# A change to a kernel

A Trainium2 kernel in Tile. Each change is traced through the code before it is run; then its result is given, and at the end why.

## The inputs

From the reference program:

~~~python
D_MODEL = 1024
BATCH = 1
SEQ = 1024
DEPTH = 1
DEC_BATCH = 8
DEC_SEQ = 8
PAST_LEN = 2048
PAGE_SIZE = 128
HEAD_DIM = 64
N_HEADS_A = 12
DILATED_BRANCHES = ((128, 1), (512, 4), (2048, 16))
WIN_MAX = 2048
Q_BLOCK = 128
N_BUCKETS = 32
BUCKET_MAX_DIST = 2048
N_HEADS_B = 4
DK_B = 32
DV_B = 64
GATE_RANK = 16
GATE_NORM = 16.0
GLA_CHUNK = 16
WIDTH_A = N_HEADS_A * HEAD_DIM
WIDTH_BK = N_HEADS_B * DK_B
WIDTH_BV = N_HEADS_B * DV_B
MIX_WIDTH = WIDTH_A + WIDTH_BV
PROJ_SPLITS = (WIDTH_A, WIDTH_A, WIDTH_A, WIDTH_BK, WIDTH_BK, WIDTH_BV, WIDTH_BV, GATE_RANK)
PROJ_WIDTH = sum(PROJ_SPLITS)
D_FF = 2816
EPS = 1e-6
kernel_name = 'hybrid_dilated_gla_macaron_step'
_drawn_inputs = setup_inputs
def setup_inputs(seed: int = 0) -> dict:
    key = jax.random.key(seed)
    ks = jax.random.split(key, 24)
    f32 = jnp.float32
    def nrm(k, shape, scale):
        return jax.random.normal(k, shape, f32) * scale
    w_buf = min(WIN_MAX, PAST_LEN)
    return {
        'x_prompt': nrm(ks[0], (BATCH, SEQ, D_MODEL), 1.0),
        'x_sample': nrm(ks[1], (DEC_BATCH, DEC_SEQ, D_MODEL), 1.0),
        'cache_win_k': nrm(ks[2], (DEPTH, DEC_BATCH, w_buf, N_HEADS_A, HEAD_DIM), 1.0),
        'cache_win_v': nrm(ks[3], (DEPTH, DEC_BATCH, w_buf, N_HEADS_A, HEAD_DIM), 1.0),
        'state_gla': nrm(ks[4], (DEPTH, DEC_BATCH, N_HEADS_B, DK_B, DV_B), 0.5),
        'ffn1_norm': 1.0 + nrm(ks[5], (DEPTH, D_MODEL), 0.02),
        'ffn1_w1': nrm(ks[6], (DEPTH, D_MODEL, D_FF), D_MODEL ** -0.5),
        'ffn1_w3': nrm(ks[7], (DEPTH, D_MODEL, D_FF), D_MODEL ** -0.5),
        'ffn1_w2': nrm(ks[8], (DEPTH, D_FF, D_MODEL), D_FF ** -0.5),
        'mix_norm': 1.0 + nrm(ks[9], (DEPTH, D_MODEL), 0.02),
        'w_in': nrm(ks[10], (DEPTH, D_MODEL, PROJ_WIDTH), D_MODEL ** -0.5),
        'q_norm': 1.0 + nrm(ks[11], (DEPTH, HEAD_DIM), 0.02),
        'k_norm': 1.0 + nrm(ks[12], (DEPTH, HEAD_DIM), 0.02),
        'rel_bias': nrm(ks[13], (N_BUCKETS, N_HEADS_A), 0.2),
        'w_gk2': nrm(ks[14], (DEPTH, GATE_RANK, WIDTH_BK), GATE_RANK ** -0.5),
        'b_gk': nrm(ks[15], (DEPTH, WIDTH_BK), 0.1),
        'gla_norm': 1.0 + nrm(ks[16], (DEPTH, DV_B), 0.02),
        'w_out': nrm(ks[17], (DEPTH, MIX_WIDTH, D_MODEL), MIX_WIDTH ** -0.5),
        'ffn2_norm': 1.0 + nrm(ks[18], (DEPTH, D_MODEL), 0.02),
        'ffn2_w1': nrm(ks[19], (DEPTH, D_MODEL, D_FF), D_MODEL ** -0.5),
        'ffn2_w3': nrm(ks[20], (DEPTH, D_MODEL, D_FF), D_MODEL ** -0.5),
        'ffn2_w2': nrm(ks[21], (DEPTH, D_FF, D_MODEL), D_FF ** -0.5),
    }
def setup_inputs(seed=0):
    import zlib
    import numpy as np
    out = dict(_drawn_inputs(seed))
    spreads = {}
    factors = {'ffn1_norm': 4.793,
     'q_norm': 37.404,
     'k_norm': 9.77,
     'rel_bias': 11.008,
     'gla_norm': 47.508,
     'ffn2_norm': 7.607}
    for name, (base, spread) in spreads.items():
        noise = np.random.default_rng([zlib.crc32(name.encode()), seed]).standard_normal(out[name].shape)
        drawn = base * np.exp(spread * noise) if base else spread * noise
        out[name] = __import__('jax').numpy.asarray(drawn.astype(out[name].dtype))
    for name, factor in factors.items():
        out[name] = (out[name] * factor).astype(out[name].dtype)
    return out
~~~

## The kernel

This version passes the check below. Parts that the changes do not touch are left out, as marked.

~~~python
import math
from contextlib import ExitStack
import numpy as np
import concourse.bass as bass
import concourse.tile as tile
from concourse import mybir
F32 = mybir.dt.float32
F32R = mybir.dt.float32r
AF = mybir.ActivationFunctionType
ALU = mybir.AluOpType
PSUM = bass.MemoryType.PSUM
DRAM = bass.MemoryType.DRAM
P = 128
NT = 1088
NP = 1024
CH = ((0, 364), (364, 362), (726, 362))
CA = ((0, 384), (384, 384), (768, 320))
NF = 22
GROUPS = ((0, 2), (2, 2), (4, 3), (7, 3), (10, 3), (13, 3), (16, 3), (19, 3))
EPS = 1e-6
COPY = "aaad"
BIG = 3.0e38
NKEY = 1288
NPC = 4
PC = 322
GW = 1152
C = 72
ORDER = (
# ... lines 29 to 49 left out
LOG_EXP = "natural_log_exp_and_others"
# ... lines 51 to 73 left out
class _Weights:
    def __init__(self, k, pool, units, el="pool"):
        self.k, self.pool, self.units, self.el = k, pool, units, el
        self.raw, self.hl = {}, {}
    def load(self, j, k=0, nk=8):
        if j < len(self.units):
            if k == 0:
                self.raw[j] = self.pool.tile(list(self.units[j].shape), F32, tag="raw", name="raw", bufs=2)
            self.k.nc.sync.dma_start(out=self.raw[j][:, k : k + nk], in_=self.units[j][:, k : k + nk])
    def prep(self, j, k=0, nk=8):
        if j < len(self.units):
            if k == 0:
                w = self.units[j].shape[2]
                self.hl[j] = self.pool.tile([P, 2, 8, w], F32R, tag="hl", name="hl", bufs=2)
            for q in range(k, k + nk, 4):
                s = slice(q, min(q + 4, k + nk))
                self.k.split(self.raw[j][:, s], self.hl[j][:, 0, s], self.hl[j][:, 1, s], el=self.el)
    def start(self):
        self.load(0)
        self.load(1)
        self.prep(0)
    def take(self, j):
        return self.hl.pop(j)
    def ahead(self, j):
        self.prep(j + 1)
        self.load(j + 2)
class _Kernel:
    def __init__(self, nc, tc, a):
        self.nc, self.tc, self.a = nc, tc, a
        self.mm = nc.tensor.matmul
    def split(self, x, hi, lo, eh="act", el="pool"):
        nc = self.nc
        if eh == "act":
            nc.scalar.copy(hi, x)
        else:
            nc.vector.tensor_copy(hi, x)
        e = nc.gpsimd if el == "pool" else nc.vector
        e.tensor_tensor(out=lo, in0=x, in1=hi.bitcast(F32), op=ALU.subtract)
    def rsqrt(self, v, y, t):
        nc = self.nc
        nc.vector.tensor_scalar(out=v, in0=v, scalar1=EPS, scalar2=None, op0=ALU.add)
        nc.scalar.activation(y, v, AF.Ln)
        nc.scalar.activation(y, y, AF.Exp, scale=-0.5)
        nc.vector.tensor_tensor(out=t, in0=y, in1=y, op=ALU.mult)
        nc.vector.tensor_tensor(out=t, in0=t, in1=v, op=ALU.mult)
        nc.vector.tensor_scalar(out=t, in0=t, scalar1=-0.5, scalar2=1.5, op0=ALU.mult, op1=ALU.add)
        nc.vector.tensor_tensor(out=y, in0=y, in1=t, op=ALU.mult)
    def norm_part(self, pool, k, c, gain, first=False):
        nc = self.nc
        c0, n = CH[c]
        s = slice(c0, c0 + n)
        x = self.xT[:, k, s]
        g = gain[:, k : k + 1]
        nc.scalar.activation(self.hH[:, k, s], x, AF.Copy, scale=g)
        nc.vector.scalar_tensor_tensor(
            out=self.hL[:, k, s], in0=x, scalar=g, in1=self.hH[:, k, s].bitcast(F32), op0=ALU.mult, op1=ALU.subtract
        )
        if k == 0:
            nc.scalar.activation(self.acc[:, s], x, AF.Square)
            return
        if first:
            sq = pool.tile([P, 2, 364], F32, tag="g", name="nsq", bufs=10)[:, 0, :n]
        else:
            sq = pool.tile([P, 384], F32, tag="t1", name="nsq", bufs=2)[:, :n]
        if first and k in (1, 2, 4, 5, 7):
            nc.gpsimd.tensor_tensor(out=sq, in0=x, in1=x, op=ALU.mult)
        else:
            nc.scalar.activation(sq, x, AF.Square)
        e = nc.vector if first else nc.gpsimd
        e.tensor_tensor(out=self.acc[:, s], in0=self.acc[:, s], in1=sq, op=ALU.add)
    def rsqrt_wide(self, pool, p, y, n):
        nc = self.nc
        y = y[:, :n]
        v = pool.tile([P, 384], F32, tag="t1", name="nv", bufs=2)[:, :n]
        t = pool.tile([P, 384], F32, tag="t1", name="nt", bufs=2)[:, :n]
        nc.vector.tensor_scalar(out=v, in0=p[:, :n], scalar1=EPS, scalar2=None, op0=ALU.add)
        nc.scalar.activation(y, v, AF.Ln)
        nc.scalar.activation(y, y, AF.Exp, scale=-0.5)
        nc.scalar.activation(t, y, AF.Square)
        nc.vector.scalar_tensor_tensor(out=t, in0=t, scalar=-0.5, in1=v, op0=ALU.mult, op1=ALU.mult)
        nc.vector.scalar_tensor_tensor(out=y, in0=t, scalar=1.5, in1=y, op0=ALU.add, op1=ALU.mult)
    def norm_finish(self, pool, ps, chunks=range(3), preload=True):
        if 0 in chunks and preload:
            self.tc.keep_in_program_order(self.nc.scalar.preload_act_table_set(LOG_EXP))
        for c0, n in (CH[c] for c in chunks):
            p = ps.tile([P, 512], F32, tag="b", name="psn")
            y = self.rstd[:, c0 : c0 + n]
            self.mm(p[:, :n], lhsT=self.onesd, rhs=y, start=True, stop=True)
            self.rsqrt_wide(pool, p, y, n)
    def ffn(self, pool, ps, w, w0, w2, after, beside=iter(())):
# ... lines 164 to 166 left out
        def project(f, ci):
            c0, n = CH[ci]
            pp[f, ci] = []
            for half in range(2):
                p = ps.tile([P, 512], F32, tag="b", name="ps1")
                pp[f, ci].append(p)
                self.project(p, w.hl[w0 + f], c0, n, slice(128 * half, 128 * half + 128), P)
        def gate(f, ci):
            c0, n = CH[ci]
            p1, p3 = pp.pop((f, ci))
            t1 = pool.tile([P, 384], F32, tag="t1", name="t1", bufs=2)
            t3 = pool.tile([P, 384], F32, tag="t3", name="t3", bufs=2)
# ... lines 179 to 183 left out
            g = pool.tile([P, 2, 364], F32R, tag="g", name="g", bufs=10)
            gts[f, ci] = g
            self.split(t3[:, :n], g[:, 0, :n], g[:, 1, :n], el="dve")
        def one(f, ci):
            project(f, ci)
            gate(f, ci)
        raw2 = {}
        def load2(gi, d):
            f0, nf = GROUPS[gi]
            raw2[gi, d] = pool.tile([P, 3, 128], F32, tag="raw2", name="raw2", bufs=2)
            nc.sync.dma_start(out=raw2[gi, d][:, :nf], in_=w2[d, :, f0 : f0 + nf, :])
        def prep2(gi, d):
            nf = GROUPS[gi][1]
            raw = raw2.pop((gi, d))
            hl = pool.tile([P, 2, 3, 128], F32R, tag="hl2", name="hl2", bufs=3)
            self.split(raw[:, :nf], hl[:, 0, :nf], hl[:, 1, :nf], eh="dve", el="dve")
            w2t[gi, d] = hl
        def two(gi):
            f0, nf = GROUPS[gi]
            last = gi == len(GROUPS) - 1
            for d in range(8):
# ... lines 205 to 209 left out
                for ci, (c0, n) in enumerate(CH):
                    p = ps.tile([P, 512], F32, tag="b", name="ps2")
                    i = 0
                    for j in range(nf):
                        g = gts[f0 + j, ci]
                        for wt, gp in ((0, 0), (0, 1), (1, 0)):
                            self.mm(
                                p[:, :n], lhsT=hl[:, wt, j, :], rhs=g[:, gp, :n], start=i == 0, stop=i == 3 * nf - 1
                            )
                            i += 1
                    xs = self.xT[:, d, c0 : c0 + n]
                    nc.vector.scalar_tensor_tensor(
                        out=xs, in0=p[:, :n], scalar=0.5, in1=xs, op0=ALU.mult, op1=ALU.add
# ... lines 223 to 256 left out
    def project(self, p, hl, h0, n, cs, m):
        i = 0
        for k in range(8):
            for wt, h in ((0, self.hH), (0, self.hL), (1, self.hH)):
                self.mm(p[:m, :n], lhsT=hl[:, wt, k, cs], rhs=h[:, k, h0 : h0 + n], start=i == 0, stop=i == 23)
                i += 1
    def inputs(self, pool, ps, w, G):
        nc, a = self.nc, self.a
        def chunks(j, width, use):
            for ci, (c0, n) in enumerate(CA):
                p = ps.tile([P, 512], F32, tag="b", name="psg")
                self.project(p, w.hl[j], c0, n, slice(0, width), width)
                use(ci, c0, n, p)
                if ci == 0:
                    w.ahead(j)
                yield 24 * 0.43 * n
            w.take(j)
        def columns(j, width, dst, scale=None, first=None):
            def use(ci, c0, n, p):
                if first is not None and ci == 0:
                    first()
                r = self.rstd[:width, c0 : c0 + n]
                flat = dst.rearrange("p c r -> p (c r)")
                parts = [(flat[:width, c0 : min(c0 + n, NP)], p[:width, : min(n, NP - c0)], r[:, : min(n, NP - c0)])]
                if c0 + n > NP:
                    o = NP - c0
                    parts.append(
                        (
                            dst[:width, 64:, :8],
# ... lines 286 to 296 left out
            return chunks(j, width, use)
        yield from columns(0, P, G["q"], scale=32.0**-0.5, first=lambda: self.norm_finish(pool, ps))
        yield from columns(1, P, G["k"])
        lr = G["b"]
        yield from columns(2, 16, lr)
        for j in range(3):
            c = slice(384 * j, 384 * j + 384)
            p = ps.tile([P, 512], F32, tag="b", name="psx")
# ... lines 305 to 316 left out
        def value(m):
            def use(ci, c0, n, p):
                z = pool.tile([P, 384], F32, tag="z", name="zv", bufs=4)
                nc.vector.tensor_tensor(out=z[:, :n], in0=p[:, :n], in1=self.rstd[:, c0 : c0 + n], op=ALU.mult)
                if later:
                    later.pop(0)()
                later.append(lambda: self.turn_values(pool, ps, z, m, ci))
            return use
        def query_key(j):
            def use(ci, c0, n, p):
                z = pool.tile([P, 384], F32, tag="z", name="z", bufs=4)
                nc.vector.tensor_tensor(out=z[:, :n], in0=p[:, :n], in1=self.rstd[:, c0 : c0 + n], op=ALU.mult)
                sq = pool.tile([P, 384], F32, tag="sq", name="sq", bufs=1)
                nc.scalar.activation(sq[:, :n], z[:, :n], AF.Square)
                hl = pool.tile([P, 2, 384], F32R, tag="hl", name="sqhl", bufs=2)
                self.split(sq[:, :n], hl[:, 0, :n], hl[:, 1, :n], eh="act", el="dve")
                if later:
                    later.pop(0)()
                later.append(lambda: self.finish_qk(pool, ps, z, hl, j, ci))
            return use
        def gate(m):
            def use(ci, c0, n, p):
                z = pool.tile([P, 384], F32, tag="z", name="zr", bufs=4)
# ... lines 340 to 360 left out
    def turn_values(self, pool, ps, z, m, ci):
# ... lines 362 to 364 left out
        p = ps.tile([P, 512], F32, tag="b", name="psv")
# ... lines 366 to 369 left out
        v = pool.tile([P, 3, 128], F32, tag="t1", name="v", bufs=2)
# ... lines 371 to 381 left out
    def finish_gate(self, z, m, ci):
        nc = self.nc
        nc.scalar.activation(z, z, AF.Silu)
        nc.scalar.dma_start(
            out=self.gsc[3 * ci : 3 * ci + 3, :, 7 + m].rearrange("t p r -> p t r"),
            in_=z.rearrange("p (t r) -> p t r", t=3),
        )
    def finish_qk(self, pool, ps, z, hl, j, ci):
        nc, a = self.nc, self.a
        c0, n = CA[ci]
        i, which = j // 2, j % 2
        p = ps.tile([P, 512], F32, tag="b", name="pss")
        for u in range(2):
            self.mm(p[:, :n], lhsT=self.e2r, rhs=hl[:, u, :n], start=u == 0, stop=u == 1)
        y = pool.tile([P, 384], F32, tag="y", name="y", bufs=1)[:, :n]
        t = pool.tile([P, 384], F32, tag="t1", name="nt", bufs=2)[:, :n]
# ... lines 398 to 412 left out
    def beside(self, pool, G):
        nc = self.nc
        with pool("skt") as kp:
            load = self.sample_keys(kp)
            yield from self.within(pool, G, load)
            with pool("sam") as sp, pool("psS", space=PSUM) as ps:
                for cost in self.sample(sp, ps, load):
                    yield None if cost is None else 1.5 * cost
    def within(self, pool, G, load):
        nc = self.nc
        with pool("gla") as gp, pool("psL", space=PSUM) as ps:
            for n in ("q", "k", "v0", "v1", "x", "b", "o1"):
                G[n] = gp.tile([P, C, 16], F32, tag="G" + n, name="G" + n)
                if n != "x":
                    nc.gpsimd.memset(G[n][:, 64:, 8:], 0.0)
            bo = gp.tile([P, 2, P], F32, tag="gt", name="bo", bufs=3)
            nc.sync.dma_start(out=bo, in_=self.a["bo"])
            self.bor = gp.tile([P, 2, P], F32R, tag="bor", name="bor")
# ... lines 431 to 437 left out
    def linear_within(self, pool, ps, G):
# ... lines 439 to 447 left out
        nc.gpsimd.memset(w, 1.0)
        nc.gpsimd.memset(w[:, :, 0:1], 0.0)
        nc.vector.tensor_tensor_scan(
            out=flat(b), data0=flat(w), data1=flat(x), initial=0.0, op0=ALU.mult, op1=ALU.add
        )
        O = (G["x"], G["o1"])
        items = []
        for d in range(16):
            for c0 in (0, 36) if d <= 8 else (0,):
                items.append((d, c0, 36 if d <= 8 else 72))
        def products(it):
            d, c0, nc_ = it
            m = 16 - d
            cs = slice(c0, c0 + nc_)
            n = nc_ * m
            S = pool.tile([P, 576], F32, tag="gs", name="gs", bufs=2)
            Sv = S[:, :n].rearrange("p (c r) -> p c r", r=m)
            nc.gpsimd.tensor_tensor(out=Sv, in0=q[:, cs, d:], in1=k[:, cs, :m], op=ALU.mult)
            if d:
                D = pool.tile([P, 576], F32, tag="gd", name="gd", bufs=2)
# ... lines 468 to 471 left out
            H = pool.tile([P, 2, 576], F32R, tag="gh", name="gh", bufs=2)
            self.split(S[:, :n], H[:, 0, :n], H[:, 1, :n], el="dve")
            return H
        def add(it, H):
# ... lines 476 to 478 left out
            for u in range(0, nc_, step):
                for i in range(2):
                    p = ps.tile([P, 512], F32, tag="L", name="psL", bufs=3)
                    n = step * m
                    for s in range(2):
                        self.mm(p[:, :n], lhsT=self.bor[:, i], rhs=H[:, s, u * m : u * m + n], start=s == 0, stop=s == 1)
                    pv = p[:, :n].rearrange("p (c r) -> p c r", r=m)
                    cs = slice(c0 + u, c0 + u + step)
                    vv = v[i][:, cs, :m]
                    ov = O[i][:, cs, d:]
                    if d == 0:
                        nc.vector.tensor_tensor(out=ov, in0=pv, in1=vv, op=ALU.mult)
                    else:
                        t = pool.tile([P, 512], F32, tag="gt", name="gt", bufs=3)
                        tv = t[:, :n].rearrange("p (c r) -> p c r", r=m)
                        nc.vector.tensor_tensor(out=tv, in0=pv, in1=vv, op=ALU.mult)
                        nc.gpsimd.tensor_tensor(out=ov, in0=ov, in1=tv, op=ALU.add)
        prev = None
        for it in items + [None]:
            H = products(it) if it is not None else None
# ... lines 499 to 507 left out
    def linear_states(self, pool, ps):
        nc, a = self.nc, self.a
        st = pool.tile([P, 9, 64], F32, tag="st", name="st", bufs=2)
        nc.gpsimd.memset(st[:, 0], 0.0)
        ms = pool.tile([P, 3, 36], F32, tag="gms", name="gms")
        qm = []
        for z in range(2):
            t = pool.tile([P, 8, 32], F32, tag="qm", name="qm", bufs=2)
            nc.gpsimd.memset(t, 0.0)
            qm.append(t)
        loaded = {}
        def load(T):
            g = pool.tile([P, 7, 128], F32, tag="g7", name="g7", bufs=2)
            nc.sync.dma_start(out=g, in_=self.gsc[T, :, :7])
            loaded[T] = g
        def chunks(t):
            return t.rearrange("p (j r) -> p j r", r=16)
        def prepare(T):
            g = loaded[T]
            b = chunks(g[:, 2])
            w = pool.tile([P, 2, 128], F32, tag="gw", name="gw", bufs=2)
            bl = pool.tile([P, 8], F32, tag="gbl", name="gbl", bufs=2)
            nc.vector.tensor_tensor(
                out=chunks(w[:, 0]), in0=b[:, :, 15:16].broadcast_to([P, 8, 16]), in1=b, op=ALU.subtract
            )
            nc.scalar.activation(w[:, 0], w[:, 0], AF.Exp, scale=1.0 / 16)
            nc.scalar.activation(w[:, 1], g[:, 2], AF.Exp, scale=1.0 / 16)
            nc.scalar.activation(bl, b[:, :, 15], AF.Exp, scale=1.0 / 16)
            kd = pool.tile([P, 128], F32, tag="kdT", name="kdT", bufs=2)
            nc.gpsimd.tensor_tensor(out=kd, in0=g[:, 1], in1=w[:, 0], op=ALU.mult)
            for u in range(2):
                nc.gpsimd.tensor_tensor(
                    out=qm[T % 2].rearrange("p (g u) c -> p g u c", u=2)[:, :, u, 16 * u : 16 * u + 16],
                    in0=g[:, 0].rearrange("p (g u r) -> p g u r", u=2, r=16)[:, :, u],
                    in1=w[:, 1].rearrange("p (g u r) -> p g u r", u=2, r=16)[:, :, u],
# ... lines 543 to 548 left out
        for T in range(9):
# ... lines 550 to 552 left out
            if T % 3 == 0:
                on = pool.tile([P, 3, 4, 64], F32, tag="on", name="on", bufs=1)
                gr = pool.tile([P, 3, 2, 128], F32, tag="gr", name="gr", bufs=1)
                nc.sync.dma_start(out=gr, in_=self.gsc[T : T + 3, :, 7:9].rearrange("t p i r -> p t i r"))
            if T == 7:
                sS = pool.tile([P, 64, 8], F32, tag="st", name="sS", bufs=2)
                nc.sync.dma_start(out=sS, in_=a["s0"])
            p = ps.tile([P, 512], F32, tag="T", name="psR", bufs=4)
            for j, src in enumerate((kdT, g[:, 3], g[:, 4])):
                nc.tensor.transpose(p[:, 128 * j : 128 * j + 128], src, self.ident)
            kd = pool.tile([P, 128], F32, tag="kd", name="kd", bufs=2)
            nc.scalar.copy(kd, p[:, :128])
            vx = []
            for u in range(2):
                vx.append(pool.tile([P, 2, 8, 64], F32, tag="vx", name="vx", bufs=3))
                if u == 0:
                    nc.vector.tensor_tensor(
                        out=vx[u],
                        in0=p[:, 128 + 128 * u : 256 + 128 * u]
                        .rearrange("p (h v) -> p h v", h=2)
                        .unsqueeze(2)
                        .broadcast_to([P, 2, 8, 64]),
                        in1=self.cmask.unsqueeze(1).unsqueeze(3).broadcast_to([P, 2, 8, 64]),
                        op=ALU.mult,
                    )
                else:
                    for j in range(8):
                        nc.scalar.activation(
                            vx[u][:, :, j],
                            p[:, 256:384].rearrange("p (h v) -> p h v", h=2),
                            AF.Copy,
# ... lines 584 to 588 left out
            p = ps.tile([P, 512], F32, tag="T", name="psD", bufs=4)
            for h in range(4):
                r = slice(32 * h, 32 * h + 32)
                self.mm(
                    p[r, :],
                    lhsT=kd[:, r],
                    rhs=vx[h // 2][:, h % 2].rearrange("p j v -> p (j v)"),
                    start=True,
                    stop=True,
                    tile_position=(0, 32 * h),
                )
            if T < 8:
                for j in range(8):
# ... lines 602 to 607 left out
                        op1=ALU.add,
                    )
                src = st[:, :8]
            else:
                fin = pool.tile([P, 64, 8], F32, tag="vx", name="fin", bufs=3)
                nc.vector.tensor_tensor(
                    out=fin, in0=sS, in1=bl.unsqueeze(1).broadcast_to([P, 64, 8]), op=ALU.mult
                )
                nc.vector.tensor_tensor(out=fin, in0=fin, in1=p.rearrange("p (j v) -> p v j", v=64), op=ALU.add)
                nc.sync.dma_start(out=a["glas"], in_=fin)
                src = sS.rearrange("p v j -> p j v")
            yield 1000
            sb = []
            for u in range(2):
                sb.append(pool.tile([P, 4, 4, 64], F32, tag="vx", name="sb", bufs=3))
                nc.gpsimd.tensor_tensor(
                    out=sb[u],
                    in0=src[:, 4 * u : 4 * u + 4].unsqueeze(2).broadcast_to([P, 4, 4, 64]),
                    in1=self.hmask.unsqueeze(1).unsqueeze(3).broadcast_to([P, 4, 4, 64]),
                    op=ALU.mult,
                )
            if T < 7:
                s2 = pool.tile([P, 9, 64], F32, tag="st", name="st", bufs=2)
                nc.gpsimd.tensor_copy(s2[:, 0], st[:, 8])
                st = s2
            elif T == 7:
                nc.sync.dma_start(out=a["glap"], in_=st[:, 8])
            yield 10
            p = ps.tile([P, 512], F32, tag="T", name="psE", bufs=4)
            for i in range(2):
                self.mm(p[:, 128 * i : 128 * i + 128], lhsT=g[:, 5 + i], rhs=self.ident, start=i == 0, stop=False)
            for u in range(2):
                for c in range(4):
                    j = 2 * c + u
                    self.mm(
                        p[32 * c : 32 * c + 32, :256],
                        lhsT=qm[T % 2][:, j],
                        rhs=sb[j // 4][:, j % 4].rearrange("p h v -> p (h v)"),
                        start=False,
                        stop=u == 1,
                        tile_position=(0, 32 * c),
                    )
            o2 = on[:, T % 3].rearrange("p h v -> p (h v)")
            nc.scalar.copy(o2, p[:, :256])
            sq = pool.tile([P, 4, 64], F32, tag="gsq", name="gsq", bufs=2)
            nc.scalar.activation(sq.rearrange("p h v -> p (h v)"), p[:, :256], AF.Square)
            nc.vector.tensor_reduce(out=ms[:, 0, 4 * T : 4 * T + 4], in_=sq, axis=mybir.AxisListType.X, op=ALU.add)
            yield 1600
            if T % 3 < 2:
                continue
            z = slice(4 * (T - 2), 4 * T + 4)
            nc.vector.tensor_scalar(out=ms[:, 0, z], in0=ms[:, 0, z], scalar1=1.0 / 64, scalar2=None, op0=ALU.mult)
            self.rsqrt(ms[:, 0, z], ms[:, 1, z], ms[:, 2, z])
            nc.vector.tensor_tensor(
                out=on.rearrange("p t h v -> p (t h) v"),
                in0=on.rearrange("p t h v -> p (t h) v"),
                in1=ms[:, 1, z].unsqueeze(2).broadcast_to([P, 12, 64]),
                op=ALU.mult,
            )
            yield 10
            for u in range(3):
                W = T - 2 + u
                p = ps.tile([P, 512], F32, tag="T", name="psF", bufs=4)
# ... lines 671 to 676 left out
                o = pool.tile([P, 2, 128], F32, tag="gob", name="gob", bufs=2)
# ... lines 678 to 686 left out
                if W < 8:
                    s = slice(128 * W, 128 * W + 128)
                    self.split(o, self.hH[:, 6:8, s], self.hL[:, 6:8, s])
                else:
# ... lines 691 to 694 left out
    def sample_keys(self, pool):
        self.kts = {}
        order = [(i, j) for i in range(6) for j in range(NPC)]
        def load():
            if order:
                i, j = order.pop(0)
                self.kts[i, j] = pool.tile([P, 8, PC + 6], F32, tag="kt", name="kt", bufs=3)
                self.nc.sync.dma_start(out=self.kts[i, j][:, :, :320], in_=self.a["kin"][i, j])
        return load
    def sample(self, pool, ps, loadk):
        nc, a = self.nc, self.a
        mask = pool.tile([P, 4], F32, tag="m4", name="m4")
        nc.sync.dma_start(out=mask, in_=a["m4"])
        sqs = []
        for z in range(2):
            t = pool.tile([P, 8, 32], F32, tag="sqs", name="sqs", bufs=2)
            nc.gpsimd.memset(t, 0.0)
            sqs.append(t)
        kts, vts = self.kts, {}
        vorder = [(i, j) for i in range(6) for j in range(10)]
        def loadv():
            if vorder:
                i, j = vorder.pop(0)
                vts[i, j] = pool.tile([P, 8, 128], F32, tag="vt", name="vt", bufs=8)
                nc.sync.dma_start(out=vts[i, j], in_=a["vin"][i, j])
# ... lines 720 to 722 left out
        for i in range(6):
            bias = pool.tile([P, NKEY], F32, tag="sbias", name="sbias", bufs=1)
            nc.sync.dma_start(
                out=bias, in_=self.sB[16 * i : 16 * i + 16].unsqueeze(0).broadcast_to([8, 16, NKEY])
            )
            while self.vdone <= i:
                yield None
            vn = pool.tile([8, 8, 128], F32, tag="svn", name="svn", bufs=1)
# ... lines 731 to 737 left out
            for e in range(2):
                r = slice(64 * e, 64 * e + 64)
                for u in range(2):
                    o = 16 * u + 8 * e
                    nc.gpsimd.tensor_copy(
                        qs.rearrange("p (g u) c -> p g u c", u=2)[r, :, u, o : o + 8], zz[r, :, u]
                    )
            p = ps.tile([P, 512], F32, tag="U", name="psK", bufs=1)
            nc.tensor.transpose(p[:64, :128], ks, self.ident)
            ko = pool.tile([64, 128], F32, tag="sko", name="sko", bufs=1)
# ... lines 748 to 751 left out
            e = pool.tile([P, NKEY], F32, tag="se", name="se", bufs=1)
            s = pool.tile([P, 8], F32, tag="ss", name="ss", bufs=2)
            for j in range(NPC):
# ... lines 755 to 757 left out
                if j == NPC - 1:
                    nc.gpsimd.tensor_copy(kt[:, :, 320:328], ks.rearrange("p (b t) -> p b t", t=8))
                p = ps.tile([P, 512], F32, tag="A", name="psA", bufs=2)
                for u in range(2):
                    for g in range(4):
                        self.mm(
                            p[32 * g : 32 * g + 32, :n],
                            lhsT=qs[:, 2 * g + u],
                            rhs=kt[:, 2 * g + u, :n],
                            start=u == 0,
                            stop=u == 1,
                            tile_position=(0, 32 * g),
                        )
                nc.vector.tensor_tensor_reduce(
# ... lines 772 to 786 left out
            pt = pool.tile([P, 11, 128], F32, tag="spt", name="spt", bufs=1)
            for j0, nj in ((0, 4), (4, 4), (8, 3)):
                p = ps.tile([P, 4, 128], F32, tag="U", name="psU", bufs=1)
# ... lines 790 to 798 left out
            po = ps.tile([P, 512], F32, tag="W", name="psW", bufs=1)
            for j in range(11):
                for g in range(4):
                    m = P if j < 10 else 8
                    src = vts[i, j] if j < 10 else vn
                    self.mm(
                        po[32 * g : 32 * g + 32, :256],
                        lhsT=pt[:m, j, 32 * g : 32 * g + 32],
                        rhs=src[:m, 2 * g : 2 * g + 2].rearrange("p u c -> p (u c)"),
                        start=j == 0,
                        stop=j == 10,
                        tile_position=(0, 32 * g),
                    )
                if j < 10:
# ... lines 813 to 815 left out
            m = pool.tile([P, 4, 64], F32, tag="sm", name="sm", bufs=1)
            nc.vector.tensor_tensor(
                out=m,
                in0=po[:, :256].rearrange("p (x d) -> p x d", x=4),
                in1=mask.unsqueeze(2).broadcast_to([P, 4, 64]),
                op=ALU.mult,
            )
            ov = pool.tile([P, 64], F32, tag="sov", name="sov", bufs=1)
            nc.vector.tensor_reduce(out=ov, in_=m.rearrange("p x d -> p d x"), axis=mybir.AxisListType.X, op=ALU.add)
            yield 300
            p = ps.tile([P, 512], F32, tag="U", name="psY", bufs=1)
            nc.tensor.transpose(p[:64, :128], ov, self.ident)
            t = pool.tile([64, 8, 2, 8], F32, tag="soT", name="soT", bufs=1)
# ... lines 829 to 834 left out
    def attention(self, inputs, pool, ps):
        nc = self.nc
        heads = {}
        def load(h):
            i, e = h // 2, h % 2
            q = inputs.tile([P, NP], F32R, tag="q", name="q", bufs=2)
            kh = inputs.tile([P, NP], F32R, tag="kh", name="kh", bufs=2)
            kl = inputs.tile([P, NP], F32R, tag="kl", name="kl", bufs=2)
            f = []
            for u, src in enumerate((self.qsc, self.a["kT"])):
                f.append(inputs.tile([P, NP], F32, tag="f", name="f", bufs=1))
                for w in range(2):
                    nc.sync.dma_start(out=f[u][64 * w : 64 * w + 64], in_=src[64 * h : 64 * h + 64])
            o = slice(64, 128)
            el = nc.gpsimd if h else nc.vector
            nc.vector.tensor_copy(q, f[0])
            el.tensor_tensor(out=q[o], in0=f[0][o], in1=q[o].bitcast(F32), op=ALU.subtract)
            nc.vector.tensor_copy(kh, f[1])
            el.tensor_tensor(out=kl, in0=f[1], in1=kh.bitcast(F32), op=ALU.subtract)
            b = inputs.tile([P, NP], F32, tag="bias", name="bias", bufs=2)
            z = self.Z[h]
            nc.sync.dma_start(out=b, in_=bass.AP(z.tensor, z.offset + 127, [[GW - 1, P], [1, NP]]))
            if e == 0:
                v = pool.tile([P, 8, 128], F32, tag="v", name="va", bufs=2)
                nc.sync.dma_start(
                    out=v, in_=self.a["vp"][:, 128 * i : 128 * i + 128].rearrange("(t p) c -> p t c", p=P)
                )
            else:
                v = heads[h - 1][3]
            heads[h] = (q, kh, kl, v, b)
        def scores(h, g):
            q, kh, kl, v, b = heads[h]
            out = []
            ss = pool.tile([P, 2, 4], F32, tag="s", name="s", bufs=6)
            for n in (2 * g, 2 * g + 1):
                w = 128 * (n + 1)
                e = pool.tile([P, w], F32, tag=f"e{n}", name="e", bufs=2 if n < 4 else 1)
                s = ss[:, n % 2]
                out.append((e, s, w))
                for j, o in enumerate(range(0, w, 512)):
                    m = min(512, w - o)
                    mm = max(m, 256)
                    p = ps.tile([P, 512], F32, tag="S", name="psS", bufs=2)
# ... lines 878 to 902 left out
        def invert(s):
            nc.vector.reciprocal(out=s[:, :, 3:4], in_=s[:, :, 2:3])
            d = pool.tile([P, 2, 64], F32, tag="dg", name="dg", bufs=4)
            nc.scalar.copy(d, s[:, :, 3:4].to_broadcast([P, 2, 64]))
            return d.rearrange("p n c -> p (n c)")
        def turn(es, g, kp):
            p = ps.tile([P, 4, 128], F32, tag="T", name="psT", bufs=4)
# ... lines 910 to 914 left out
            t = pool.tile([P, 4, 128], F32, tag="pt", name="pt", bufs=5)
# ... lines 916 to 920 left out
        def weigh(h, g, es, pts):
# ... lines 922 to 924 left out
            if g % 2 == 0 and e == 0:
                outs[i, g // 2] = pool.tile([P, 512], F32, tag="o", name="o", bufs=3)
            p = ps.tile([P, 512], F32, tag="O", name="psO", bufs=2)
            nc.tensor.transpose(p[:, 128:256], es[2], self.ident)
            rb = pool.tile([P, P], F32, tag="rb", name="rb", bufs=2)
            nc.scalar.copy(rb, p[:, 128:256])
            for k in range(2 * g + 2):
                for n in range(2):
                    if k <= 2 * g + n:
                        self.mm(
                            p[64 * n : 64 * n + 64, :128],
                            lhsT=v[:, k, r],
                            rhs=pts[k // 2][k, n],
                            start=k == 0,
                            stop=k == 2 * g + n,
                            tile_position=(0, 64 * n),
                        )
            for n in range(2):
                o, c = slice(64 * n, 64 * n + 64), slice(256 * (g % 2) + 128 * n, 256 * (g % 2) + 128 * n + 128)
                nc.vector.tensor_tensor(out=outs[i, g // 2][r, c], in0=p[o, :128], in1=rb[o], op=ALU.mult)
            if g % 2 and e == 1:
                z = slice(512 * (g // 2), 512 * (g // 2) + 512)
                self.split(outs.pop((i, g // 2)), self.hH[:, i, z], self.hL[:, i, z], eh="dve", el="dve")
        order = [(h, g) for h in range(12) for g in range(4)]
# ... lines 949 to 954 left out
        for x in range(len(order) + lag):
            if 0 < x <= len(order):
                es[x - 1].append(invert(es[x - 1].pop()))
            sc = None
            if x < len(order):
# ... lines 960 to 967 left out
            while sc is not None or u < kps:
                cost = 0
                if u < kps:
                    pts.append(turn(es[x - lag], order[x - lag][1], u))
                    cost += 440
                    u += 1
# ... lines 974 to 979 left out
            if x >= lag:
                h, g = order[x - lag]
                weigh(h, g, es.pop(x - lag), pts)
                if h == 3 and g == 3:
                    t = pool.tile([P, 512], F32, tag="o", name="so", bufs=3)[:, :384].rearrange("p (i t) -> p i t", i=6)
# ... lines 985 to 987 left out
    def out_proj(self, ps, w, after):
        nc = self.nc
        for d in range(8):
            hl = w.hl[d // 2]
            nc.sync.dma_start(out=self.xT[:, d], in_=self.xsp[:, d])
            for ci, (c0, n) in enumerate(CH):
                p = ps.tile([P, 512], F32, tag="b", name="pso")
                self.project(p, hl, c0, n, slice(128 * (d % 2), 128 * (d % 2) + 128), P)
                xs = self.xT[:, d, c0 : c0 + n]
                nc.vector.tensor_tensor(out=xs, in0=p[:, :n], in1=xs, op=ALU.add)
                if ci == 0 and d % 2 == 0:
# ... lines 999 to 1001 left out
    def biases(self, pool, ps):
        nc, a = self.nc, self.a
        tiles = {}
        def load(j):
            tiles[j] = [pool.tile([P, 322], F32, tag=f"bias{u}", name=f"bias{u}") for u in range(3)]
            if j < 4:
                c = slice(288 * j, 288 * j + 288)
                src = ((a["oneh"][:, c], 32), None, (a["logc"][:, c], 12))
            else:
                c = slice(322 * (j - 4), 322 * (j - 4) + 322)
                src = ((a["ohs"][:, 0, c], P), (a["ohs"][:, 1, c], P), (a["mks"][:, c], 96))
            for t, x in zip(tiles[j], src):
                if x is not None:
                    nc.sync.dma_start(out=t[: x[1], : x[0].shape[1]], in_=x[0])
        load(0)
        yield
        for j in range(8):
            t = tiles.pop(j)
            p = ps.tile([P, 512], F32, tag="b", name="psb")
            if j < 4:
                c, m, dst = slice(288 * j, 288 * j + 288), 12, self.G
                self.mm(p[:12, :288], lhsT=self.relb, rhs=t[0][:32, :288], start=True, stop=True)
            else:
                c, m, dst = slice(322 * (j - 4), 322 * (j - 4) + 322), 96, self.sB
                for u in range(2):
                    self.mm(
                        p[:96, :322],
                        lhsT=self.rels[:, u].rearrange("p h t -> p (h t)"),
# ... lines 1030 to 1039 left out
        for h in range(12):
            nc.sync.dma_start(out=self.Z[h], in_=self.G[h : h + 1].broadcast_to([P, GW]))
            if h % 2:
                yield
    def run(self):
        nc, tc, a = self.nc, self.tc, self.a
        self.gready, self.done, self.vdone = False, 0, 0
        with ExitStack() as top:
            self.dram = top.enter_context(tc.tile_pool(name="dram", bufs=1, space=DRAM))
            cp = top.enter_context(tc.tile_pool(name="const", bufs=1))
            def const(name, shape):
                t = cp.tile(shape, F32, tag=name, name=name)
                nc.sync.dma_start(out=t, in_=a[name])
                return t
            def pool(name, **k):
                return tc.tile_pool(name=name, bufs=1, reuse_waits="tile", **k)
            tc.keep_in_program_order(nc.scalar.preload_act_table_set(LOG_EXP))
            self.rstd = cp.tile([P, NT], F32, tag="rstd", name="rstd")
            self.acc = self.rstd
            self.onesd = cp.tile([P, P], F32, tag="onesd", name="onesd")
            nc.vector.memset(self.onesd, 1.0 / 1024)
            self.g1 = const("g1", [P, 8])
            d = self.dram.tile
            self.qsc = d([768, NP], F32, name="qsc")
# ... lines 1064 to 1071 left out
            for b in range(8):
                for src, dst in (("ck", "wk"), ("cv", "wv_s")):
                    for j in range(2):
                        lo, n = (8 + 1020 * j) * 768, 1020 * 768
                        self.copies.append(
                            lambda b=b, src=src, dst=dst, lo=lo, n=n: nc.sync.dma_start(
                                out=a[dst][b, lo - 8 * 768 : lo - 8 * 768 + n].rearrange("(p n) -> p n", p=1020),
                                in_=a[src][b, lo : lo + n].rearrange("(p n) -> p n", p=1020),
                            )
                        )
            late = self.copies[20:]
            self.copies = self.copies[:20]
            def hpool(stack):
                hp = stack.enter_context(pool("hp", side="right"))
                self.hH = hp.tile([P, 8, NT], F32R, tag="hH", name="hH")
                self.hL = hp.tile([P, 8, NT], F32R, tag="hL", name="hL")
            w13a = [a["w13a"][f] for f in range(NF)]
            mix = [a["wgl"][u] for u in (0, 1)] + [a["wlr"]] + [a["wgl"][u] for u in (2, 3)]
            mix += [a["wgl"][4 + i] if kind == "r" else a["wvp" if kind == "v" else "wqk"][i] for kind, i in ORDER]
            w13b = [a["w13b"][f] for f in range(NF)]
            hs = ExitStack()
            hpool(hs)
            with pool("wts") as wp:
                w = _Weights(self, wp, w13a)
                with pool("xp", side="right") as xp:
                    self.xT = xp.tile([P, 8, NT], F32, tag="xT", name="xT")
                    with pool("ffn") as fp, pool("ps", space=PSUM) as ps0:
                        ps = _Bank(ps0, 8)
                        def load_x(c, k, nk):
                            s = slice(CH[c][0], sum(CH[c]))
                            nc.sync.dma_start(out=self.xT[:, k : k + nk, s], in_=a["xT"][:, k : k + nk, s])
                        for k in range(0, 8, 2):
                            load_x(0, k, 2)
                            w.load(0, k, 2)
                        for c in (1, 2):
                            for k in (0, 4):
                                load_x(c, k, 4)
                            if c == 1:
                                w.load(1)
                        for c in range(3):
                            for k in range(8):
                                self.norm_part(fp, k, c, self.g1, first=True)
                                if c == 0 and k % 2:
                                    w.prep(0, k - 1, 2)
                        def constants():
                            self.gm = const("gm", [P, 8])
                            self.g2 = const("g2", [P, 8])
                            self.qg = const("qg", [P, 1])
                            nc.vector.tensor_scalar(out=self.qg, in0=self.qg, scalar1=-0.0625, scalar2=None, op0=ALU.mult)
                            self.kg = const("kg", [P, 1])
                            nc.vector.tensor_scalar(out=self.kg, in0=self.kg, scalar1=-0.5, scalar2=None, op0=ALU.mult)
                            self.eps = cp.tile([P, 1], F32, tag="eps", name="eps")
                            nc.vector.memset(self.eps, EPS)
                            self.gg = const("gg", [P, 1])
                            self.bgk = const("bgk", [P, 1])
                            self.wgk = const("wgk", [16, P])
                            e2 = fp.tile([P, 384], F32, tag="t1", name="e2", bufs=2)[:, :P]
                            nc.sync.dma_start(out=e2, in_=a["e2"])
                            self.e2r = cp.tile([P, P], F32R, tag="e2r", name="e2r")
                            nc.vector.tensor_copy(self.e2r, e2)
                            self.ident = const("ident", [P, P])
                            self.cmask = const("cmask", [P, 8])
                            self.hmask = const("hmask", [P, 4])
                            self.relb = const("relb", [32, 12])
                            self.rels = cp.tile([P, 2, 12, 8], F32, tag="rels", name="rels")
                            nc.gpsimd.memset(self.rels, 0.0)
                            for t in range(8):
                                nc.sync.dma_start(
                                    out=self.rels[32 * (t % 4) : 32 * (t % 4) + 32, t // 4, :, t], in_=a["relb"]
                                )
                            yield
                            yield from self.biases(fp, ps)
                        self.ffn(
                            fp,
                            ps,
                            w,
                            0,
                            a["w2a"],
                            lambda d, c: self.norm_part(fp, d, c, self.gm),
                            constants(),
                        )
                    nc.sync.dma_start(out=self.xsp, in_=self.xT)
            with pool("wm") as wp, pool("qk") as qp, pool("ps", space=PSUM) as ps0:
                w = _Weights(self, wp, mix, el="dve")
                self.sqk = qp.tile([P, 2, 6, 64], F32, tag="sqk", name="sqk")
                w.start()
                G = {}
                _interleave(tc, [(self.beside(pool, G), 300), (self.inputs(qp, _Bank(ps0, 4), w, G), 0)])
            hs.close()
            with ExitStack() as hs:
# ... lines 1162 to 1168 left out
                with pool("wts") as wp, pool("xp", side="right") as xp:
                    w = _Weights(self, wp, [a["wout"][u] for u in range(4)] + w13b)
                    w.start()
                    self.xT = xp.tile([P, 8, NT], F32, tag="xT", name="xT")
                    with pool("ffn") as fp, pool("ps", space=PSUM) as ps0:
                        ps = _Bank(ps0, 8)
                        def next_norm(c):
                            for k in range(8):
                                self.norm_part(fp, k, c, self.g2)
                        self.out_proj(ps, w, next_norm)
                        self.copies = late
                        self.ffn(
                            fp,
                            ps,
                            w,
                            4,
                            a["w2b"],
                            lambda d, c: nc.sync.dma_start(
                                out=a["yT"][:, d, CH[c][0] : CH[c][0] + CH[c][1]],
                                in_=self.xT[:, d, CH[c][0] : CH[c][0] + CH[c][1]],
                            ),
                        )
class _Bank:
    def __init__(self, pool, bufs):
        self.pool, self.bufs = pool, bufs
    def tile(self, shape, dt, tag, name):
        return self.pool.tile(shape, dt, tag=tag, name=name, bufs=self.bufs)
def _bucket(dist):
    d = np.maximum(dist, 1).astype(np.float32)
    large = 16 + (np.log(d / np.float32(16)) / np.float32(math.log(128.0)) * np.float32(16)).astype(np.int32)
    return np.where(dist < 16, dist, np.minimum(large, 31))
def _count(dist):
    d = np.asarray(dist)
    c = (d <= 128).astype(int) + ((d % 4 == 0) & (d <= 512)) + ((d % 16 == 0) & (d <= 2048))
    return np.where(d >= 0, c, 0)
def _constants():
# ... lines 1205 to 1214 left out
    c["logc"] = np.tile(np.where(ok, np.log(np.maximum(cnt, 1).astype(np.float64)), -BIG).astype(f), (12, 1))
    t = np.arange(8)
    row = np.concatenate([1536 + np.arange(512), (16 * np.arange(96)[:, None] + t[None]).ravel(), 2048 + t])
# ... lines 1218 to 1225 left out
    c["mks"] = np.tile(np.where(ok, np.log(np.maximum(cnt, 1).astype(np.float64)), -BIG).astype(f), (12, 1))
    p = np.arange(128)
    c["cmask"] = (p[:, None] // 16 == t[None]).astype(f)
    c["hmask"] = (p[:, None] // 32 == np.arange(4)[None]).astype(f)
    c["bo"] = (p[:, None, None] // 32 == np.arange(2)[None, :, None] * 2 + p[None, None] // 64).astype(f)
    c["e2"] = ((p[:, None] // 64 == p[None] // 64) / 64.0).astype(f)
# ... lines 1232 to 1234 left out
def _arrays(i):
# ... lines 1236 to 1238 left out
    x = np.concatenate([g["x_prompt"].reshape(NP, 1024), g["x_sample"].reshape(64, 1024)])
    out["xT"] = c(x.T.reshape(8, 128, NT).transpose(1, 0, 2))
    for n in ("k", "v"):
        out["c" + n] = g["cache_win_" + n].reshape(8, 2048 * 768)
# ... lines 1243 to 1249 left out
    for s, n in (("a", "ffn1"), ("b", "ffn2")):
        w = np.stack([g[n + "_w1"].reshape(1024, NF, 128), g[n + "_w3"].reshape(1024, NF, 128)], 2)
        out["w13" + s] = c(w.reshape(8, 128, NF, 256).transpose(2, 1, 0, 3))
        out["w2" + s] = c(g[n + "_w2"].reshape(NF, 128, 8, 128).transpose(2, 1, 0, 3))
    for s, n in (("g1", "ffn1_norm"), ("gm", "mix_norm"), ("g2", "ffn2_norm")):
        out[s] = c(g[n].reshape(8, 128).T)
    w = g["w_in"].reshape(1024, 3088)
    def cut(lo, hi, m):
        return c(w[:, lo:hi].reshape(8, 128, (hi - lo) // m, m).transpose(2, 1, 0, 3))
# ... lines 1259 to 1263 left out
    out["qg"] = c(np.tile(g["q_norm"].reshape(64, 1), (2, 1)))
    out["kg"] = c(np.tile(g["k_norm"].reshape(64, 1), (2, 1)))
    out["gg"] = c(np.tile(g["gla_norm"].reshape(64, 1), (2, 1)))
# ... lines 1267 to 1271 left out
_OUTS = {
# ... lines 1273 to 1280 left out
def _build(arrays):
    import concourse.bacc as _bacc
    nc = _bacc.Bacc("TRN2", target_bir_lowering=False, num_devices=1)
    a = {}
    for name, v in arrays.items():
        a[name] = nc.dram_tensor(f"in_{name}", v.shape, mybir.dt.from_np(v.dtype), kind="ExternalInput").ap()
    for name, shape in _OUTS.items():
        a[name] = nc.dram_tensor(f"out_{name}", shape, F32, kind="ExternalOutput").ap()
    with tile.TileContext(nc, schedule_with_timeline_sim=True) as tc:
        _Kernel(nc, tc, a).run()
    return nc
# ... lines 1292 to 1310 left out
~~~

## The check

Each version is built for the chip and then run in the instruction-level simulator with its race detector on. The run must end, and the outputs must be finite and agree with the reference within bounds. A version can fail by a data race, a semaphore race, a deadlock, NaN or inf, wrong values, a read of memory that it has not written, or a refusal by the build. The simulator fills memory that was never written with NaN and refuses most reads of bytes that still belong to an earlier tile. Tile gives a tile its slot at its first write; tiles of one tag take their slots in the order in which the code first writes them, while other ready work may be reordered; a deadlock over slots is found when the kernel is built.

## Change 1, to the kernel above

~~~diff
--- before.py
+++ after.py
@@ -617,15 +617,6 @@
                 nc.sync.dma_start(out=a["glas"], in_=fin)
                 src = sS.rearrange("p v j -> p j v")
             yield 1000
-            sb = []
-            for u in range(2):
-                sb.append(pool.tile([P, 4, 4, 64], F32, tag="vx", name="sb", bufs=3))
-                nc.gpsimd.tensor_tensor(
-                    out=sb[u],
-                    in0=src[:, 4 * u : 4 * u + 4].unsqueeze(2).broadcast_to([P, 4, 4, 64]),
-                    in1=self.hmask.unsqueeze(1).unsqueeze(3).broadcast_to([P, 4, 4, 64]),
-                    op=ALU.mult,
-                )
             if T < 7:
                 s2 = pool.tile([P, 9, 64], F32, tag="st", name="st", bufs=2)
                 nc.gpsimd.tensor_copy(s2[:, 0], st[:, 8])
@@ -637,16 +628,18 @@
             for i in range(2):
                 self.mm(p[:, 128 * i : 128 * i + 128], lhsT=g[:, 5 + i], rhs=self.ident, start=i == 0, stop=False)
             for u in range(2):
-                for c in range(4):
-                    j = 2 * c + u
-                    self.mm(
-                        p[32 * c : 32 * c + 32, :256],
-                        lhsT=qm[T % 2][:, j],
-                        rhs=sb[j // 4][:, j % 4].rearrange("p h v -> p (h v)"),
-                        start=False,
-                        stop=u == 1,
-                        tile_position=(0, 32 * c),
-                    )
+                for z in range(4):
+                    for c in range(4):
+                        j, h = 2 * c + u, (c + z) % 4
+                        r = slice(32 * h, 32 * h + 32)
+                        self.mm(
+                            p[32 * c : 32 * c + 32, 64 * h : 64 * h + 64],
+                            lhsT=qm[T % 2][r, j],
+                            rhs=src[r, j],
+                            start=False,
+                            stop=u == 1,
+                            tile_position=(32 * h, 32 * c),
+                        )
             o2 = on[:, T % 3].rearrange("p h v -> p (h v)")
             nc.scalar.copy(o2, p[:, :256])
             sq = pool.tile([P, 4, 64], F32, tag="gsq", name="gsq", bufs=2)
~~~

### Trace

1. The diff, in order.
 - Hunk 1 removes two `sb` tiles per trip in `linear_states` (tag `vx`, bufs 3) and their two GpSimd multiplies of `src` by `self.hmask`.
 - Hunk 2 replaces 8 matmuls (K=128, 256 columns, `tile_position=(0, 32 * c)`) by 32 matmuls (K=32, 64 columns, `tile_position=(32 * h, 32 * c)`). They go into the same `psE` tile `p` (tag `T`, bufs 4, one bank) and read `qm[T % 2][r, j]` and `src[r, j]` directly.

2. Arithmetic. The old term for head h was the sum over all 128 partitions of `qm[:, j]` times `src[:, j]` times `hmask[:, h]`. `c["hmask"]` is 1 where `p // 32 == h`, so only partitions 32h to 32h+31 contributed. The new `r = slice(32 * h, 32 * h + 32)` keeps exactly those, and the output columns 64h to 64h+63 are head h of the former `p h v` layout. For fixed c and u, z = 0..3 gives h = c, c+1, c+2, c+3 mod 4, so every head is visited once. The values agree.

3. Indices for `j = 2 * c + u`. At u=0 it is 0, 2, 4, 6; at u=1 it is 1, 3, 5, 7. `src` is `st[:, :8]` for T<8, so `src[r, j]` is [32, 64]. At T=8 it is `sS.rearrange("p v j -> p j v")`, and `src[r, j]` is [32, 64] with a step of 8 elements, still on dim-0 partitions. `qm[T % 2][r, j]` is [32, 32] and the output `p[32c:32c+32, 64h:64h+64]` is [32, 64]. The shapes agree.

4. Operand legality. Both inputs start at SBUF partition 32h and the output at 32c. The Trainium skill's TensorE page asks that the tile position's row match the inputs' start and its column match the output's start, each at 0/32/64/96. (32h, 32c) does so. Inputs are fp32 in SBUF on both sides, with no dtype mix.

5. Accumulation bits. Do 64-column pieces lose the identity matmuls' term or gain stale data? The identity matmul at i=0 has `start=i == 0` and M=128, so it clears the bits of the whole bank in all four quadrants and sets columns 0..127. The i=1 matmul finds columns 128..255 clear, overwrites them and sets their bits. All 32 new matmuls have `start=False` and add onto set bits. No later start clears anything. The sums are sound provided the writes land one after another.

6. Slots of `vx`. A trip formerly made vx, vx, sb, sb; now it makes vx, vx, and at T=8 also `fin`. Three slots suffice for that order, since `fin` is third in its trip. The `psD` matmuls consume the vx tiles, so nothing holds them past the trip.

7. Slots of `st`, bufs 2. The TensorE reads of `st` now come after the write of `s2`. Trip 0: st0 in slot A, `s2` into B, then the matmuls read A. Trip 1: the next `s2` needs A, which waits for trip 0's matmuls, and those depend on nothing newer. Trip 7: `sS` needs the slot of the state used at T=6, whose matmuls were written earlier. Trip 8 reads `sS`, written by DMA at T=7. There is no cycle, and each read has a prior writer: `st[:, 0]` by memset or copy, and `st[:, 1:9]` by the per-j update whose tail (`op1=ALU.add,`) is printed while its middle is left out, unchanged.

8. `qm` contents. Both buffers are memset whole, and each `prepare` writes the same 16-column halves. The old matmul read the same bytes, merely all partitions at once, so the new read is a subset. Reuse of `qm[T % 2]` at T+2 is tracked by Tile against the TensorE reads.

9. Concurrency inside TensorE. Formerly every matmul after the identity pair had K=128 at row 0, so successive ones differed only in column tile. The skill's PSUM page says different column tiles may access one bank at the same time, on disjoint partitions. Now the row tile varies. First trip, u=0, as (row tile, column tile):
 - z=0: (0,0), (1,1), (2,2), (3,3)
 - z=1: (1,0), (2,1), (3,2), (0,3)
 - z=3, the last: (3,0), (0,1), (1,2), (2,3)
 All write the one `psE` bank. Neighbours such as (0,0) and (1,1) occupy disjoint parts of the array. The TensorE page gives matmuls on distinct tiles starts about 4 ns apart, while 64 columns take at least 64/2.4 = 27 ns. They are therefore in flight together.

10. Does the diagonal order help? It keeps the four members of one z in four different quadrants. Yet quadrant 0 is written by (0,0) and then, four instructions later, by (1,0): about 16 ns later at that start spacing, inside the 27 ns stream. That is one bank, one quadrant and two row tiles. (1,0) does share row group 1 with (1,1), but different column tiles of a row group can also run together, as the 4×4 packing figure shows. Even at z=0 the quoted AWS rule says that different row tiles are not able to access the same bank at the same time, with software left to synchronise.

11. Does anything order them? No wait is written between them. All are TensorE instructions, which Tile leaves in queue order. The skill's PSUM page states that starts and completions are in program order, but that closes only which finishes first, not overlap; two TensorE writes from different row tiles of one tiling mode into one bank × quadrant were measured to raise `PSUM_COLLISION`. Tile's bank protection excepts exactly this case and calls for a separate PSUM tile per row tile. Here all four row tiles share `p`. The suspicion stands.

12. Neighbours. The identity pair uses all rows and columns, hence shares array cells with each small tile. `nc.scalar.copy(o2, p[:, :256])` and the Square wait for the matmuls by Tile's semaphores. On GpSimd the `s2` copy only loses its predecessors; no hand-written wait goes with the removed block.

13. Weighing. Values, shapes, slots and accumulation bits all hold. Row tiles 0 to 3 write one PSUM bank with nothing between them, first met at T=0 and repeated in all nine trips. The forecast is a PSUM bank conflict reported by the race detector; the doubt is whether the detector treats the diagonal order as sufficiently separated.

Verdict before the run: it fails with a data race (chance of passing: 17 in 100).

### Result

The version failed with a data race.

~~~text
PsumBankConflict: PSUM bank conflict (core 0): PE WRITE(psE_11710) and the earlier PE WRITE(psE_11710) both use PSUM bank 4, partitions 96-127, and nothing orders them: the earlier instruction is PE instruction #7397 and engine PE is only synchronized with PE instructions through #7386. PSUM collision: two Tensor Engine matmuls from different row tiles (stationary operands at SBUF partitions 96 and 0, tiling mode 32x32) write the same PSUM bank quadrant (partitions 96-127 and 96-127) without ordering. The PE array runs different row tiles of one tiling mode concurrently; on trn2 this is NRT error 1004 (PSUM_COLLISION) at 4 or more fp32 columns per matmul and silently wrong sums at 1-2 columns.
Prior Instruction I-11716 :  PE Matmult out=[dt.float32@psE_11710_set+49344:[[512, 32], [1, 64]]] in=[dt.float32@st_11494_set+55680:[[576, 32], [1, 64]], dt.float32@qm_11497_set+24768:[[256, 32], [1, 32]]] start_tensor_calc=False stop_tensor_calc=False tile_size=(32, 32) tile_position=(96, 96) 
Current Instruction I-11720 :  PE Matmult out=[dt.float32@psE_11710_set+49152:[[512, 32], [1, 64]]] in=[dt.float32@st_11494_set+384:[[576, 32], [1, 64]], dt.float32@qm_11497_set+192:[[256, 32], [1, 32]]] start_tensor_calc=False stop_tensor_calc=False tile_size=(32, 32) tile_position=(0, 96) 
~~~

## Trying a fix

Steps 9 to 11 found this fault: matmuls at tile_position (96, 96) and (0, 96) both write psE_11710, bank 4, partitions 96-127, unordered. A repair must give each head's row tile its own PSUM tile; queue order supplies no wait, so reordering inside `p` cannot.

~~~diff
--- before.py
+++ after.py
@@ -625,7 +625,9 @@
                 nc.sync.dma_start(out=a["glap"], in_=st[:, 8])
             yield 10
-            p = ps.tile([P, 512], F32, tag="T", name="psE", bufs=4)
-            for i in range(2):
-                self.mm(p[:, 128 * i : 128 * i + 128], lhsT=g[:, 5 + i], rhs=self.ident, start=i == 0, stop=False)
+            pe = []
+            for h in range(4):
+                pe.append(ps.tile([P, 512], F32, tag="T", name="psE", bufs=4))
+                r = slice(64 * (h % 2), 64 * (h % 2) + 64)
+                self.mm(pe[h][:, :64], lhsT=g[:, 5 + h // 2], rhs=self.ident[:, r], start=True, stop=False)
             for u in range(2):
                 for z in range(4):
@@ -634,5 +636,5 @@
                         r = slice(32 * h, 32 * h + 32)
                         self.mm(
-                            p[32 * c : 32 * c + 32, 64 * h : 64 * h + 64],
+                            pe[h][32 * c : 32 * c + 32, :64],
                             lhsT=qm[T % 2][r, j],
                             rhs=src[r, j],
@@ -641,8 +643,9 @@
                             tile_position=(32 * h, 32 * c),
                         )
-            o2 = on[:, T % 3].rearrange("p h v -> p (h v)")
-            nc.scalar.copy(o2, p[:, :256])
+            for h in range(4):
+                nc.scalar.copy(on[:, T % 3, h], pe[h][:, :64])
             sq = pool.tile([P, 4, 64], F32, tag="gsq", name="gsq", bufs=2)
-            nc.scalar.activation(sq.rearrange("p h v -> p (h v)"), p[:, :256], AF.Square)
+            for h in range(4):
+                nc.scalar.activation(sq[:, h], pe[h][:, :64], AF.Square)
             nc.vector.tensor_reduce(out=ms[:, 0, 4 * T : 4 * T + 4], in_=sq, axis=mybir.AxisListType.X, op=ALU.add)
             yield 1600
~~~

Bank h now receives only row tile h after its own full-array identity matmul, so no two row tiles meet in a bank. Each start clears only that head's bank, and columns 64(h % 2) onward of `self.ident` select the head's half of `g[:, 5 + h // 2]`. The risk is slots: four `psE` tiles fill all four slots of tag `T`. Earlier `T` tiles should drain without them, and no fifth is needed before the copies, so a deadlock looks unlikely. Chance of passing: 85 in 100.

The patched version passed the check.

The run confirms that one PSUM tile per row tile removes the conflict and that four slots of `T` suffice; the patched version was not run on a chip. It cures the fault and keeps the 32-row matmuls without `sb`. It takes three more `T` slots in each trip: `psE` now fills all four where it filled one, so no other `T` tile can be live while all four `psE` tiles are. It also needs four identity matmuls in place of two and eight ScalarE instructions in place of two. "must give each head's row tile its own PSUM tile" is too strong: full-row matmuls would also do, at the change's cost.

## Why change 1 failed

The rule, from the Trainium skill's PSUM page, is that TensorE writes from different row tiles of one tiling mode may not overlap in one bank and quadrant; `start=False` adds no wait. Before the change every state matmul spanned all 128 rows, so only column tiles differed, on disjoint quadrants. On a chip, matmuls of 64 fp32 columns are above the page's threshold of 4 for error 1004.

The trace in hindsight. Steps 9 to 11 decided it, and they hold. Step 10's example, (0,0) then (1,0) in quadrant 0, is not the pair reported, but the same distance of four instructions and the same rule apply to (3,3) then (0,3). The result settles the doubt in step 13: the diagonal order does not satisfy the detector. The passing run of the patched version showed no other fault in the patched version itself.

To carry over. When a full-row matmul is split into row tiles, list (row tile, bank, quadrant) for all the writes that no wait separates, not only for neighbours: the reported pair is four matmuls apart. Different row tiles of one tiling mode must not share a bank and quadrant unordered, and a diagonal issue order does not separate them. One PSUM tile per row tile does.
